# Two modulated transformer layers with differential and neighbourhood attention

A Trainium2 kernel in Tile, and a series of changes to it. Each change is traced through the code, then its result is given.

The kernel carries 768 tokens of width 1024, six tiles of 128 rows, through feed-forward and attention blocks joined by gated residual updates. Operands are split into a high and a low float32r part, and `mm3` accumulates three of their products in PSUM tiles from `psum_g` and `psum_y`. After each block, ScalarE sums squares of the result, GpSimd raises the mean plus `EPS` to the power -0.5, and VectorE applies the gate in `gated` and the scale in the residual update of `rest`. `Main` and `Attention` hand out SBUF slots by tag, and Python generators interleave the tracing of modulation, normalisation and matmul work. Tile derives every semaphore from the accesses to tiles and frees a slot after the last accessor of its tile.

## The inputs

The reference program's inputs, by name, type and shape:

~~~text
x: float32 [1, 512, 1024]
c: float32 [1, 1024]
ctx: float32 [1, 256, 1024]
c_ctx: float32 [1024]
ada_w: float32 [2, 1024, 9216]
ada_b: float32 [2, 9216]
norm_g: float32 [2, 6, 1024]
ffn_w_in: float32 [2, 2, 1024, 5632]
ffn_w_out: float32 [2, 2, 2816, 1024]
da_w_in: float32 [1, 1024, 3072]
da_w_out: float32 [1, 1024, 1024]
da_lambda: float32 [1, 4, 64]
da_subln_g: float32 [1, 128]
na_w_in: float32 [1, 1024, 3072]
na_w_out: float32 [1, 1024, 1024]
na_rpb: float32 [1, 16, 15, 31]
rw_mu: float32 [0, 6, 1024]
rw_w_in: float32 [0, 1024, 3072]
rw_w_out: float32 [0, 1024, 1024]
rw_w0: float32 [0, 2, 1024]
rw_w1: float32 [0, 2, 1024, 64]
rw_w2: float32 [0, 2, 64, 1024]
rw_a0: float32 [0, 2, 1024]
rw_a1: float32 [0, 2, 1024, 64]
rw_a2: float32 [0, 2, 64, 1024]
rw_g1: float32 [0, 1024, 160]
rw_g2: float32 [0, 160, 1024]
rw_k_k: float32 [0, 1024]
rw_k_a: float32 [0, 1024]
rw_r_k: float32 [0, 16, 64]
rw_ln_g: float32 [0, 1024]
rw_ln_b: float32 [0, 1024]
~~~

## The kernel

This version passes the check below. Parts that the changes do not touch are left out, as marked.

~~~python
import math
from contextlib import ExitStack
import concourse.bass as bass
import concourse.tile as tile
from concourse import mybir
from concourse.masks import make_identity
from concourse._compat import with_exitstack
STAGE = 0
F32 = mybir.dt.float32
F32R = mybir.dt.float32r
BF16 = mybir.dt.bfloat16
AF = mybir.ActivationFunctionType
ALU = mybir.AluOpType
AX = mybir.AxisListType
PSUM = bass.MemoryType.PSUM
DRAM = bass.MemoryType.DRAM
P = 128
D = 1024
KC = D // P
DFF = 2816
NF = DFF // P
NCTX = 256
NLAT = 512
NTOK = NCTX + NLAT
NT = NTOK // P
EPS = 1e-6
LAM_INIT = 0.8 - 0.6 * math.exp(-0.3 * 0)
SWAP16 = [i ^ 16 for i in range(32)]
EARLY = (6, 6, 6, 6)
LATE = (5, 5)
# ... lines 31 to 38 left out
MODLAG = 3
W1 = (4, 4, 4, 4)
W2 = ((2, 2), (2, 2), (2, 2), (2, 2))
SUMV = (2, 2, 2, 2)
EPOOL = (0, 1, 0, 1)
SPLITU = (0, 0, 1, 0)
EVAC = "AA"
JUNK = 1
START = "DAD"
LEAD = (1, 1, 2)
PASSES = ((0, 0), (0, 1), (1, 0))
@with_exitstack
def kernel_body(
# ... lines 52 to 70 left out
):
    nc = tc.nc
    const = ctx.enter_context(tc.tile_pool(name="const", bufs=1))
    wpool = ctx.enter_context(tc.tile_pool(name="wpool", bufs=3))
    upool = ctx.enter_context(tc.tile_pool(name="upool", bufs=1))
    psg = ctx.enter_context(tc.tile_pool(name="psg", bufs=2, space=PSUM))
    psy = ctx.enter_context(tc.tile_pool(name="psy", bufs=3, space=PSUM))
    dram = ctx.enter_context(tc.tile_pool(name="dram", bufs=1, space=DRAM))
    ident = const.tile([P, P], F32, name="ident")
    make_identity(nc, ident)
    meanmat = const.tile([P, P], F32, name="meanmat")
    nc.vector.memset(meanmat, 1.0 / 128.0)
    mhalf = const.tile([P, 1], F32, name="mhalf")
    nc.vector.memset(mhalf, -0.5)
    epsc = const.tile([P, 1], F32, name="epsc")
    nc.vector.memset(epsc, EPS)
    pick = const.tile([P, 32], F32, name="pick")
    nc.vector.memset(pick, 0.0)
    nc.vector.memset(pick[:, 0:1], 1.0)
    sel = const.tile([P, 2], F32, name="sel")
    nc.vector.reduce_sum(sel, ident.rearrange("p (q r) -> p r q", q=4)[:, 0:2, :], axis=AX.X)
    uhi = ulo = None
    def new_u(name):
        nonlocal uhi, ulo
        uhi = upool.tile([P, KC, NTOK], F32R, tag="uhi", name=name + "uh")
        ulo = upool.tile([P, KC, NTOK], F32R, tag="ulo", name=name + "ul")
    hdram = [dram.tile([P, D], F32, name=f"hd{t}") for t in range(NT)]
    odram = [dram.tile([P, NTOK], F32, name=f"od{u}") for u in range(KC)]
    hdr = [[dram.tile([P, NTOK], F32, name=f"hr{i}_{f}") for f in range(NF)] for i in range(2)]
    pdr = [[dram.tile([P, 2, 384], F32, name=f"pr{i}_{g}") for g in range(max(EARLY[i], EARLY[i + 2]))] for i in range(2)]
    mdram = [[dram.tile([2, D], F32, name=f"md{l}_{m}") for m in range(9)] for l in range(2)]
    def psum_g(name):
        return psg.tile([P, 512], F32, tag="g", name=name)
    def psum_y(name):
        return psy.tile([P, 2 * 512], F32, tag="y", name=name)
    def wraw(shape, name):
        return wpool.tile(shape, F32, tag="raw", name=name)
    def split(src, shape, name, dst=None, eng=nc.vector):
        if dst is None:
            hi = wpool.tile(shape, F32R, tag="whi", name=name + "h")
            lo = wpool.tile(shape, F32R, tag="wlo", name=name + "l")
        else:
            hi, lo = dst
        nc.scalar.copy(hi, src)
        eng.tensor_tensor(out=lo, in0=src, in1=hi.bitcast(F32), op=ALU.subtract)
        return hi, lo
    def mm3(ps, lhs, rhs, first=True, last=True):
        for n, (i, j) in enumerate(PASSES):
            nc.tensor.matmul(ps, lhsT=lhs[i], rhs=rhs[j], start=first and n == 0, stop=last and n == 2)
    svec = const.tile([P, 5 * KC], F32, name="svec")
# ... lines 121 to 124 left out
    mcol = const.tile([P, 2, KC, 2], F32, name="mcol")
    s32 = const.tile([P, KC, 32], F32, name="s32")
# ... lines 127 to 130 left out
    def mod_combine(m, sb, ps, gg):
        nc.vector.tensor_tensor(out=sb, in0=ps, in1=sb, op=ALU.add)
        if m % 3 == 1:
            nc.vector.tensor_tensor(out=sb, in0=sb, in1=gg, op=ALU.mult)
        elif m % 3 == 2:
            nc.vector.scalar_tensor_tensor(sb, sb, 1.0 if m == 5 else 0.5, gg, ALU.mult, ALU.mult)
    def mods_direct(pool, m, hf):
# ... lines 138 to 150 left out
        row = pool.tile([P, 512], F32, tag="araw", name=f"mr{nm}")
# ... lines 152 to 163 left out
        yield
    def by_cols(eng, dst, src, k0, n, j):
        tt = nc.vector.tensor_tensor if eng == "D" else nc.gpsimd.tensor_tensor
        if eng == "A":
            for k in range(n):
                b, a = (mcol[:, m, k0 + k, j : j + 1] for m in range(2))
                nc.scalar.activation(dst[:, k], src[:, k], AF.Identity, scale=a, bias=b)
            return
        b, a = (mcol[:, m, k0 : k0 + n, j : j + 1].to_broadcast([P, n, P]) for m in range(2))
        tt(out=dst, in0=src, in1=a, op=ALU.mult)
        tt(out=dst, in0=dst, in1=b, op=ALU.add)
    def turned(pool, t, h, name):
        un = pool.tile([P, D], F32, tag="yn", name=f"un{t}")
        r = rstd_of(pool, h, un, name)
        nc.scalar.activation(un, h, AF.Copy, scale=r)
        ps = psum_y(name + "T").rearrange("p (k n) -> p k n", k=KC)
        for k in range(KC):
            nc.tensor.transpose(ps[:, k, :], un[:, k * P : (k + 1) * P], ident)
        return ps
    def mods_steps(pool, l, m, both):
        for hf in range(2):
            c = slice(hf * 512, hf * 512 + 512)
            nm = f"{l}{m}{hf}"
            accs = [pool.tile([P, 512], F32, tag=f"acc{j}", name=f"acc{j}_{nm}") for j in range(2 if both else 1)]
            for k in range(KC):
                w = pool.tile([P, 512], F32, tag="araw", name=f"ar{nm}{k}")
# ... lines 190 to 202 left out
            bb = pool.tile([P, n], F32, tag="araw", name=f"mb{nm}")
            gg = pool.tile([P, n], F32, tag="araw", name=f"mg{nm}") if m % 3 else None
            def spread(dst, row):
                for j in range(nj):
                    src = bass.AP(tensor=row.tensor, offset=row.offset, ap=[[n, 4 // nj], [0, 32], [1, n]])
                    nc.sync.dma_start(dst[P // nj * j : P // nj * (j + 1), :], src)
# ... lines 209 to 227 left out
    def rows_for(pool, l, m, kinds, tag, rows):
        for j in kinds:
            if (tag, j) not in rows:
                r = pool.tile([P, D], F32, tag=f"{tag}0" if j == 0 else "R1", name=f"{tag}{j}_{l}{m}")
                nc.sync.dma_start(r, mdram[l][m][j].partition_broadcast(P))
                rows[tag, j] = r
    def kind(t):
        return 1 if t < 2 else 0
    def rstd_of(pool, src, junk, name, by_act=False):
        ss = pool.tile([P, 1], F32, tag="ss", name=name + "s", bufs=4)
        nc.scalar.activation(junk, src, AF.Square, scale=1.0 / 32.0, accum_out=ss)
        r = pool.tile([P, 1], F32, tag="rs", name=name + "r", bufs=4)
        if by_act:
            nc.scalar.activation(r, ss, AF.Ln, bias=epsc)
            nc.scalar.activation(r, r, AF.Exp, scale=-0.5)
            return r
        nc.gpsimd.tensor_scalar(r, ss, 1.0, EPS, ALU.mult, ALU.add)
        nc.gpsimd.tensor_tensor(out=r, in0=r, in1=mhalf, op=ALU.pow)
        return r
# ... lines 247 to 258 left out
    def to_sums(pool, t, first, un, ps, sums, name):
# ... lines 260 to 269 left out
        ta = pool.tile([P, 2, 4, P], F32, tag="R1", name=name + "ta")
        tb = pool.tile([P, 2, 4, P], F32, tag="R1", name=name + "tb")
# ... lines 272 to 291 left out
        yield
    def u_rows(pool, tiles, hs, uns, rows, pss, name, sums=None, rs=None, split_u=False):
        rs = rs or []
        n_t = len(tiles)
# ... lines 296 to 315 left out
    def load_h(pool, t, src, name):
        h = pool.tile([P, D], F32, tag="h", name=name)
        nc.sync.dma_start(h, src)
        return h
    class Work:
        def __init__(self):
            self.gens = []
        def add(self, g):
            self.gens.append(g)
        def step(self, n=1):
            for _ in range(n):
                while self.gens:
                    try:
                        next(self.gens[0])
                        break
                    except StopIteration:
                        self.gens.pop(0)
        def until(self, done):
            while self.gens and not done <= finished:
                self.step()
        def drain(self):
            while self.gens:
                self.step()
    def accumulate(ys, tiles, hT, w, first, last):
        for n, t in enumerate(tiles):
            for hf in range(2):
                c = slice(hf * 512, hf * 512 + 512)
                for q, (i, j) in enumerate(PASSES):
                    nc.tensor.matmul(
                        ys[n][:, c], lhsT=hT[i][:, n * P : (n + 1) * P], rhs=w[j][:, c],
                        start=first and q == 0, stop=last and q == 2,
                    )
    late = []
    def late_step(n=1):
        for _ in range(n):
            while late:
                if next(late[0], "end") == "end":
                    late.pop(0)
                else:
                    break
    def sums_for(pool, sets, name, f):
        n = len(sets[1]) * P
        return {
            "t1": sets[0][0], "t2": sets[1][0], "vector": SUMV[f] > 1,
            "T": [pool.tile([P, 3, 4, n], F32R, tag=f"T{x}", name=f"{name}T{x}") for x in "hl"],
        }
    class FirstGemm:
        def __init__(self, pool, l, j, sets, name, lead=False):
            self.lead = {g: self.early_a(g, g) for g in range(2)} if lead else {}
            self.pool, self.nm, self.w = pool, name, ffn_w_in[l, j]
# ... lines 366 to 377 left out
        def load(self, i):
            if i >= len(self.items) or i in self.raws:
                return
            kind_, g, x = self.items[i]
            nm = f"{self.nm}r{i}"
            if kind_ == "E":
                if g in self.lead:
                    r = [self.pool.tile([P, KC, P], F32, tag="R1", name=f"{nm}{x}") for x in range(2)]
                else:
                    r = wraw([P, 2, KC, P], nm).rearrange("p x k n -> x p k n")
                for x in range(2):
                    c = x * DFF + g * 256
                    nc.sync.dma_start(r[x], self.w[:, c : c + P].rearrange("(k p) n -> p k n", p=P))
            else:
                r = wraw([P, KC, 256], nm)
                c = x * DFF + g * 256
                nc.sync.dma_start(r, self.w[:, c : c + 256].rearrange("(k p) n -> p k n", p=P))
            self.raws[i] = r
        def prep(self, i):
# ... lines 397 to 400 left out
            if kind_ == "E":
                for x in range(2):
                    dst = None
                    if g in self.lead:
                        if x == 0:
                            o = pool.tile([P, 2, 2, KC, P], F32R, tag="T" + "hl"[g], name=f"{nm}s")
# ... lines 407 to 412 left out
            s12 = pool.tile([P, 2, 4, P], F32, tag="s12", name=nm + "s12")
            s34 = pool.tile([P, 2, 4, P], F32, tag="s34", name=nm + "s34")
# ... lines 415 to 422 left out
            else:
                ops["p1"] = pool.tile([P, self.n], F32, tag="p1", name=nm + "p")
# ... lines 425 to 430 left out
            ops["A22"] = [pool.tile([P, 4, P], F32R, tag="a22" + y, name=nm + "d" + y) for y in "hl"]
            split(a22, None, "", ops["A22"])
            yield
        def step(self, i, n=1):
            if i >= len(self.items):
                return
            if i not in self.preps:
                self.preps[i] = self.prep(i)
            pump(self.preps[i], n)
        def start(self):
            self.load(0)
            self.load(1)
            self.step(0)
        def prod(self, ps, a, b):
            for k in range(4):
                mm3(ps, [x[:, k, :] for x in a], [x[:, k, :] for x in b], k == 0, k == 3)
        def cols(self, t, k0):
            c = slice(t * P, t * P + self.n)
            return uhi[:, k0 : k0 + 4, c], ulo[:, k0 : k0 + 4, c]
        def early_a(self, i, g):
            n, pool, nm = self.n, self.pool, f"{self.nm}e{g}"
            a = self.ops[i]
            p1 = pool.tile([P, 2, 384], F32, tag="p1", name=nm + "p")
# ... lines 454 to 461 left out
        def early_b(self, i, g):
# ... lines 463 to 465 left out
            sa = [pool.tile([P, 384], F32, tag="hf", name=f"{nm}s{x}")[:, 0:n] for x in range(2)]
# ... lines 467 to 477 left out
        def group(self, i, kind_, g, x, work):
            n, pool, nm = self.n, self.pool, f"{self.nm}{'ab'[x]}{g}"
            o = self.ops[i]
            S = [[y[:, q] for y in o[s]] for s in ("S12", "S34") for q in (0, 1)]
            T = [[y[:, q] for y in self.sums["T"]] for q in range(3)]
            nx = lambda m=1: self.step(i + 1, m)
            add = lambda out, a, b: nc.vector.tensor_tensor(out=out, in0=a, in1=b, op=ALU.add)
            if x == 0:
                self.sa = pool.tile([P, 2, 2 * n], F32, tag="sa", name=nm + "sa")
            sa = self.sa
            c = [sa[:, y, :] if x == 0 else pool.tile([P, 2 * n], F32, tag=f"c{y}", name=f"{nm}c{y}") for y in range(2)]
            u2 = pool.tile([P, n], F32, tag="u2", name=nm + "u")
            nx()
            XY = psum_y(nm + "X")
            X, Y = XY[:, 0:n], XY[:, 512 : 512 + n]
# ... lines 493 to 495 left out
            if kind_ == "F":
                nc.scalar.copy(u2, X)
                V = psum_g(nm + "V")[:, 0:n]
# ... lines 499 to 505 left out
            ZW = psum_y(nm + "Z")
            Z, W = ZW[:, 0:n], ZW[:, 512 : 512 + n]
# ... lines 508 to 514 left out
            Z = psum_g(nm + "Z2")[:, 0:n]
# ... lines 516 to 521 left out
            W = psum_g(nm + "W2")[:, 0:n]
# ... lines 523 to 534 left out
            work.step(1)
        def run(self, more, work):
            pool = self.pool
            self.load(0)
# ... lines 539 to 556 left out
    def second_gemm(pool, src, w_out, sets, nk, name, l, m_gate, nxt, more, work, rate, load_src, h_in=False):
# ... lines 558 to 561 left out
        ST = 2
        def blocks_of(order):
            return [order[:ST]] + [[k] for k in order[ST:-ST]] + [order[-ST:]]
# ... lines 565 to 582 left out
        def load_o(q):
            if q >= len(seq) or q in hraw:
                return
            si, k = seq[q]
            n = len(sets[si]) * P
            c0 = sets[si][0] * P
            h = pool.tile([P, 384], F32, tag="hf", name=f"{name}h{si}{k}")
            nc.sync.dma_start(h[:, 0:n], src[k][:, c0 : c0 + n])
            hraw[q] = h
        def prep(q):
# ... lines 593 to 600 left out
            hh = [pool.tile([P, 384], F32R, tag="h" + y, name=f"{name}h{y}{si}{k}") for y in "hl"]
# ... lines 602 to 612 left out
        for pi, (si, b, bi) in enumerate(plan):
# ... lines 614 to 616 left out
            if pi + 1 < len(plan):
                for _ in plan[pi + 1][1]:
                    prep(q)
                    q += 1
            elif nxt is not None and nxt[1] != 3:
                after = FirstGemm(pool, nxt[0], nxt[1] // 6, more[0], f"f{nxt[0]}{nxt[1] // 6}")
                after.start()
            if bi == nk // 4:
                for t in tiles:
                    hs[t] = load_h(pool, t, load_src(t), f"{name}i{t}")
            if last:
                need = {(l, m_gate)} | ({nxt, (nxt[0], nxt[1] + 1)} if nxt is not None else set())
                work.until(need)
                kinds = sorted({kind(t) for t in tiles})
                rows_for(pool, l, m_gate, kinds, "G", rows)
            st = []
            for n, t in enumerate(tiles):
                if bi == 0:
                    ys[t] = psum_y(f"{name}y{t}")
                for k in b:
                    hT, w = pend[si, k]
                    for hf in range(2):
                        c = slice(hf * 512, hf * 512 + 512)
                        for p_, (i, j) in enumerate(PASSES):
                            nc.tensor.matmul(
                                ys[t][:, c], lhsT=hT[i][:, n * P : (n + 1) * P], rhs=w[j][:, c],
                                start=bi == 0 and k == b[0] and p_ == 0, stop=last and k == b[-1] and p_ == 2,
                            )
                if last:
                    yn = pool.tile([P, D], F32, tag="yn", name=f"{name}n{t}")
                    st.append((yn, gated(pool, yn, ys[t], rows["G", kind(t)], f"{name}y{t}")))
            if last:
                g = rest(pool, tiles, ys, hs, st, l, nxt, rows, more, si, final, name, kinds)
                if final and (nxt is None or nxt[1] == 3):
                    for _ in g:
                        pass
                else:
                    late.append(g)
            else:
                late_step(3 if nk == KC else 1)
                work.step(rate[si])
        return after
    HELD = 6
    def out_ahead(l, w_out, sets, done):
        tiles = sets[0]
        n = len(tiles) * P
        c0, c1 = tiles[0] * P, sets[1][0] * P
        nm = f"oa{l}"
        spare = upool.tile([P, KC * NTOK], F32, tag="ulo", name=nm + "p")
        part = spare[:, 0 : len(tiles) * D].rearrange("p (t d) -> p t d", d=D)
        stage = spare[:, 3 * D : 3 * D + (HELD + 2) * n].rearrange("p (u n) -> p u n", n=n)
        done["part"] = part
        for u in range(HELD):
            nc.sync.dma_start(stage[:, u], odram[u][:, c0 : c0 + n])
        for u in range(2):
            nc.sync.dma_start(stage[:, HELD + u], odram[u][:, c1 : c1 + n])
        raws = []
        for q in range(HELD // 2):
            raws.append(wraw([P, 2, D], f"{nm}r{q}"))
            nc.sync.dma_start(raws[q], w_out[q * 256 : q * 256 + 256, :].rearrange("(j p) n -> p j n", p=P))
        yield 9
        o = upool.tile([P, 2, HELD + 2, n], F32R, tag="uhi", name=nm + "o")
# ... lines 679 to 695 left out
    def outproj(pool, l, w_out, sets, nxt, more, ahead):
# ... lines 697 to 701 left out
        def load(q):
            if q >= len(seq) or q in oraw:
                return
            si, k = seq[q]
            if k // 2 not in raws:
                raws[k // 2] = wraw([P, 2, D], f"{name}r{k}")
                nc.sync.dma_start(
                    raws[k // 2], w_out[k // 2 * 256 : k // 2 * 256 + 256, :].rearrange("(j p) n -> p j n", p=P)
                )
            oraw[q] = None
            if q < 2:
                return
            oraw[q] = pool.tile([P, 384], F32, tag="hf", name=f"{name}h{q}")[:, 0:n]
            nc.sync.dma_start(oraw[q], odram[k][:, sets[si][0] * P : sets[si][0] * P + n])
        def prep(q):
            if q >= len(seq):
                return
            si, k = seq[q]
            load(q)
            if k not in wcache:
                wcache[k] = split(raws[k // 2][:, k % 2, :], [P, D], f"{name}w{k}")
            if q < 2:
                hh = ahead["next"][q]
            else:
                hh = [pool.tile([P, 384], F32R, tag="h" + y, name=f"{name}h{y}{q}")[:, 0:n] for y in "hl"]
# ... lines 727 to 730 left out
        def finish(si, ys):
            tiles = sets[si]
            kinds = sorted({kind(t) for t in tiles})
            rows_for(pool, l, 5, kinds, "G", rows)
            st = []
            for t in tiles:
                yn = pool.tile([P, D], F32, tag="yn", name=f"{name}n{t}")
                st.append((yn, gated(pool, yn, ys[t], rows["G", kind(t)], f"{name}y{t}")))
            late.append(
                rest(pool, tiles, ys, hs, st, l, nxt, rows, more, si, si == 1, name, kinds)
            )
        def mm(ps, q, i, c, first, last):
            hh, w = ops[q]
            mm3(ps, [x[:, i * P : (i + 1) * P] for x in hh], [x[:, c] for x in w], first, last)
        halves = (slice(0, 512), slice(512, 1024))
        ys = {t: psum_y(f"{name}y{t}") for t in sets[1]}
        after = None
        prep(0)
        q = 0
        while q < len(seq):
            si, k = seq[q]
            if si == 0:
                prep(q + 1)
                for i, t in enumerate(sets[0]):
                    hs[t] = load_h(pool, t, hdram[t], f"{name}i{t}")
                for i, t in enumerate(sets[0]):
                    for c in halves:
# ... lines 758 to 764 left out
                continue
            if q == len(seq) - 2:
                prep(q + 1)
                for t in sets[1]:
                    hs[t] = load_h(pool, t, hdram[t], f"{name}i{t}")
                if nxt is not None:
                    after = FirstGemm(pool, nxt[0], nxt[1] // 6, more[0], f"f{nxt[0]}{nxt[1] // 6}")
                    after.start()
                for i, t in enumerate(sets[1]):
                    for z in (q, q + 1):
                        for c in halves:
                            mm(ys[t][:, c], z, i, c, False, z == q + 1)
                finish(1, ys)
                break
            prep(q + 1)
            for i, t in enumerate(sets[1]):
                for c in halves:
                    mm(ys[t][:, c], q, i, c, q == 0, False)
            late_step(LATE[l])
            q += 1
        return after
    def gated(pool, yn, y, g, name):
        junk = pool.tile([P, D], BF16, tag="junk", name=name + "j")
        r = rstd_of(pool, y, junk, name)
        nc.vector.tensor_tensor(out=yn, in0=y, in1=g, op=ALU.mult)
        return r
    def rest(pool, tiles, ys, hs, st, l, nxt, rows, more, si, final, name, kinds):
        rs = []
        yns = [x[0] for x in st]
        if nxt is not None:
            rows_for(pool, nxt[0], nxt[1] + 1, kinds, "A", rows)
            rows_for(pool, nxt[0], nxt[1], kinds, "B", rows)
        for n, t in enumerate(tiles):
            cut = D // 2 if nxt is None and final and n == len(tiles) - 1 else D
            for z in range(0, D, cut):
                z = slice(z, z + cut)
                nc.vector.scalar_tensor_tensor(hs[t][:, z], yns[n][:, z], st[n][1], hs[t][:, z], ALU.mult, ALU.add)
                if nxt is None:
                    nc.sync.dma_start(out[(t - 2) * P : (t - 1) * P, z], hs[t][:, z])
            if nxt is not None:
                nc.sync.dma_start(hdram[t], hs[t])
                if n == 0:
                    rs.append(rstd_of(pool, hs[t], yns[n], f"{name}_{t}"))
            yield
        if nxt is not None:
            sums = None
            if si == 0:
                new_u(name)
            if nxt[1] != 3 and si == 1:
                sums = more[1] = sums_for(pool, more[0], name, 2 * nxt[0] + nxt[1] // 6)
            pss = [ys[t] for t in tiles] if final else [None] * len(tiles)
            yield from u_rows(pool, tiles, [hs[t] for t in tiles], yns, rows, pss, name, sums, rs, SPLITU[2 * nxt[0] + nxt[1] // 6] if nxt[1] != 3 and si else 2 * (nxt[1] == 3 and si))
    def raw_cols(w, c0, nm):
        r = wraw([P, KC, 256], nm)
        nc.sync.dma_start(r, w[:, c0 : c0 + 256].rearrange("(k p) n -> p k n", p=P))
        return r
    def v_steps(pool, w, p2, nm, got, whole=False):
        raw = raw_cols(w, 2 * D + p2 * 256, f"{nm}rv{p2}")
        parts = [split(raw[:, 4 * q : 4 * q + 4, :], [P, 4, 256], f"{nm}wv{p2}{q}") for q in range(2)]
        vh = pool.tile([P, NT, 256], F32 if whole else F32R, tag="vh", name=f"{nm}vh{p2}", bufs=2)
        vl = None if whole else pool.tile([P, NT, 256], F32R, tag="vl", name=f"{nm}vl{p2}", bufs=2)
# ... lines 826 to 843 left out
    def project(wp, lo, n, nm, evac):
        ps = psum_g(nm)
        for k in range(KC):
            mm3(ps[:, 0:n], [x[:, k, :] for x in wp], (uhi[:, k, lo : lo + n], ulo[:, k, lo : lo + n]), k == 0, k == KC - 1)
            if n > 256 and k == KC // 2 - 1:
                yield
        evac(ps[:, 0:n])
        yield
    def pump(gen, n):
        for _ in range(n):
            if next(gen, "end") == "end":
                return
    def stacked(pool, got, x, c0, name):
        hi, lo = got[x]
        st = pool.tile([P, 2, NTOK], F32R, tag=f"{x}st", name=name, bufs=2)
        for j in range(2):
            rows = slice(64 * j, 64 * j + 64)
            nc.sync.dma_start(st.bitcast(F32)[0:64, j, c0:], hi.bitcast(F32)[rows, c0:])
            nc.sync.dma_start(st.bitcast(F32)[64:128, j, c0:], (lo if x == "q" else hi).bitcast(F32)[rows, c0:])
        got[x + "st"] = st
    def score_mm(ps, got, j, qc, kc):
        rows = slice(64 * j, 64 * j + 64)
        nc.tensor.matmul(ps, lhsT=got["qst"][:, j, qc], rhs=got["kst"][:, j, kc], start=True, stop=False)
        nc.tensor.matmul(ps, lhsT=got["q"][0][rows, qc], rhs=got["k"][1][rows, kc], start=False, stop=True)
# ... lines 868 to 884 left out
        def fill(n, need=0):
            nonlocal filler
            while n > 0 or ready[0] < need:
                x = next(filler, None)
                if x is None:
                    return
                if x < 0:
                    ready[0] = -x
                n -= x > 0
# ... lines 894 to 899 left out
        def act(op, sl, st_=None):
            if op in "123":
                pump(hist[int(op) - 1], 1)
            elif op in "abc":
                pump(hist["abc".index(op)], 9)
# ... lines 905 to 930 left out
    def diff_attention(pool, ahead):
        w = da_w_in
        cs = pool.tile([P, 2, NLAT], F32, name="rope", bufs=1)
        nc.sync.dma_start(cs, rope_cs)
        gsub = const.tile([P, 1], F32, name="gsub")
        nc.sync.dma_start(gsub, da_subln.rearrange("(p o) -> p o", o=1))
        nc.vector.tensor_scalar(gsub, gsub, 1.0 - LAM_INIT, None, ALU.mult)
        lv = pool.tile([P, 4, 64], F32, name="lv", bufs=1)
        nc.sync.dma_start(lv, da_lambda.rearrange("a d -> (a d)").partition_broadcast(P).rearrange("p (a d) -> p a d", a=4))
        lp = pool.tile([P, 2, 64], F32, name="lp", bufs=1)
        lv2 = lv.rearrange("p (b c) d -> p b c d", c=2)
        nc.vector.tensor_tensor(out=lp, in0=lv2[:, :, 0, :], in1=lv2[:, :, 1, :], op=ALU.mult)
        ls = pool.tile([P, 2], F32, name="ls", bufs=1)
        nc.vector.reduce_sum(ls, lp, axis=AX.X)
        nc.scalar.activation(ls, ls, AF.Exp)
        lam = const.tile([P, 2], F32, name="lam")
# ... lines 947 to 949 left out
        def roped(wp, scale, u, x, got):
            nm = f"da{x}{u}"
            hi = pool.tile([P, NTOK], F32R, tag=f"{x}h", name=nm + "h", bufs=1 if x == "k" else 2)
            lo = pool.tile([P, NTOK], F32R, tag=f"{x}l", name=nm + "l", bufs=1 if x == "q" else 2)
            got[x] = (hi, lo)
            def plain(ps):
                c = slice(0, NCTX)
                nc.scalar.activation(hi[:, c], ps, AF.Copy, scale=scale)
                nc.vector.scalar_tensor_tensor(lo[:, c], ps, scale, hi[:, c].bitcast(F32), ALU.mult, ALU.subtract)
            def rotated(ps):
                c = slice(NCTX, NTOK)
                raw = pool.tile([P, NLAT], F32, tag="rp", name=nm + "r", bufs=3)
                nc.scalar.activation(raw, ps, AF.Copy, scale=scale)
                sw = pool.tile([P, NLAT], F32, tag="rp", name=nm + "s", bufs=3)
                nc.vector.stream_shuffle(sw, raw, SWAP16)
                nc.gpsimd.tensor_tensor(out=raw, in0=raw, in1=cs[:, 0, :], op=ALU.mult)
                nc.vector.tensor_tensor(out=sw, in0=sw, in1=cs[:, 1, :], op=ALU.mult)
                nc.vector.tensor_tensor(out=raw, in0=raw, in1=sw, op=ALU.add)
                split(raw, None, "", (hi[:, c], lo[:, c]))
# ... lines 969 to 973 left out
        def qk(u, xs="qk"):
# ... lines 975 to 978 left out
            for x, scale in (("q", 0.125), ("k", 1.0)):
# ... lines 980 to 982 left out
                if u == 0 and x == "k":
                    dst = [pool.tile([P, KC, P], F32R, tag=f"pt{y}", name=f"dawk0{y}", bufs=2) for y in range(2)]
                wp = split(raws[x][:, :, e * P : (e + 1) * P], [P, KC, P], f"daw{x}{u}", dst)
                yield from roped(wp, scale, u, x, made[u])
        def vs(p2):
            yield from v_steps(pool, w, p2, "da", made[2 * p2])
            made[2 * p2 + 1]["v"] = made[2 * p2]["v"]
        def scores(u, sl):
# ... lines 991 to 994 left out
            z = pool.tile([P, 2, 2], F32, tag="z", name=nm + "z", bufs=3)
            neg = pool.tile([P, 2, 2], F32, tag="neg", name=nm + "n", bufs=3)
            pss = [psum_y(nm + f"s{j}") for j in range(2)]
            ex = {}
            for j in range(2):
# ... lines 1000 to 1003 left out
                for i in range(len(tiles)):
                    src = pss[j][:, i * nk : (i + 1) * nk]
                    nc.vector.reduce_max(neg[:, i, j : j + 1], src, axis=AX.X, negate=True)
                    ex[i, j] = pool.tile([P, NTOK], F32, tag="ex", name=nm + f"e{i}{j}", bufs=4)
# ... lines 1008 to 1019 left out
        def values(u, sl, ps, p):
            qp = (sl + 1) // 2
            nkt = 2 if sl == 0 else 6
            if sl in (0, 1, 3):
                made[u]["pt"] = [
                    pool.tile([P, 6, 256], F32R, tag=f"pt{x}", name=f"pt{x}{u}{qp}", bufs=2) for x in range(2)
# ... lines 1026 to 1038 left out
            if qp == 0:
                made[u]["sq"] = pool.tile([P, NTOK], F32, tag="sq", name=f"sq{u}", bufs=1)
                made[u]["oo"] = pool.tile([P, NTOK], F32, tag="oo", name=f"oo{u}", bufs=1)
# ... lines 1042 to 1060 left out
    def neighbourhood(pool, ahead):
        w = na_w_in
        neg = pool.tile([P, 7, P], F32, name="nneg", bufs=1)
# ... lines 1064 to 1068 left out
        def plain(wp, scale, u, x, regions, got):
            nm = f"na{x}{u}"
            hi = pool.tile([P, NTOK], F32R, tag=f"{x}h", name=nm + "h", bufs=1 if x == "k" else 2)
            lo = pool.tile([P, NTOK], F32R, tag=f"{x}l", name=nm + "l", bufs=1 if x == "q" else 2)
            got[x] = (hi, lo)
            for (c0, n) in regions:
                c = slice(c0, c0 + n)
                def evac(ps):
                    nc.scalar.activation(hi[:, c], ps, AF.Copy, scale=scale)
                    nc.vector.scalar_tensor_tensor(lo[:, c], ps, scale, hi[:, c].bitcast(F32), ALU.mult, ALU.subtract)
                yield from project(wp, c0, n, nm + f"p{c0}", evac)
            stacked(pool, got, x, regions[0][0], nm + "st")
        raws = {}
        made = [dict() for _ in range(8)]
        def qk(u, xs="qk"):
            e = u % 2
            if e == 0:
                for x in xs:
                    raws[x] = raw_cols(w, "qk".index(x) * D + u * P, f"nar{x}{u}")
            for x, scale, regions in (("q", 0.125, [(NCTX, NLAT)]), ("k", 1.0, [(0, NCTX), (NCTX, NLAT)])):
                if x not in xs:
                    continue
                wp = split(raws[x][:, :, e * P : (e + 1) * P], [P, KC, P], f"naw{x}{u}")
                yield from plain(wp, scale, u, x, regions, made[u])
        def vs(p2):
            yield from v_steps(pool, w, p2, "na", made[2 * p2], True)
            made[2 * p2 + 1]["v"] = made[2 * p2]["v"]
        def bias_of(head):
            bp = pool.tile([P, 265], F32, tag="bp", name=f"bp{head}", bufs=2)
            nc.sync.dma_start(bp, rpb_pad[head])
            bias = pool.tile([P, 7, P], F32, tag="bias", name=f"bias{head}", bufs=4)
            for m, dl in enumerate((0, 1, -1, 0, 1, -1, 0)):
                base = bp[:, 16 * (dl + 1) : 16 * (dl + 1) + 1]
                view = bass.AP(tensor=base.tensor, offset=base.offset, ap=[list(base.ap[0]), [31, 8], [1, 16]])
                nc.gpsimd.tensor_tensor(
                    out=bias[:, m, :].rearrange("p (a b) -> p a b", a=8), in0=view,
                    in1=neg[:, m, :].rearrange("p (a b) -> p a b", a=8), op=ALU.add,
                )
            return bias
        biases = {}
        def scores(u, sl):
            b, j = divmod(sl, 2)
            head = 2 * u + j
            for x in (head, head + 2) if sl > 3 else (head,):
                if x < 16 and x not in biases:
                    biases[x] = bias_of(x)
            bias = biases[head]
            nm = f"na{head}{b}"
            ps = psum_y(nm + "s")
            ex = pool.tile([P, 640], F32, tag="ex", name=nm + "e", bufs=4)
            m2 = pool.tile([P, 2], F32, tag="m2", name=nm + "m", bufs=4)
            nl = count[b] * P
            qc = slice(NCTX + b * P, NCTX + (b + 1) * P)
            kc = NCTX + first[b] * P
            score_mm(ps[:, 512 - nl : 512], made[u], j, qc, slice(kc, kc + nl))
            score_mm(ps[:, 512:768], made[u], j, qc, slice(0, 256))
            nc.vector.tensor_tensor(
                out=ps[:, 512 - nl : 512], in0=ps[:, 512 - nl : 512],
                in1=bias[:, masks[b] : masks[b] + count[b], :].rearrange("p a b -> p (a b)"), op=ALU.add,
            )
            src = ps[:, 512 - nl : 768]
            nc.vector.reduce_max(m2[:, 0:1], src, axis=AX.X, negate=True)
            e = ex[:, 0 : nl + 256]
            nc.scalar.activation(e, src, AF.Exp, bias=m2[:, 0:1], accum_out=m2[:, 1:2])
            nc.vector.reciprocal(m2[:, 1:2], m2[:, 1:2])
            nc.vector.tensor_scalar(e, e, m2[:, 1:2], None, ALU.mult)
            return ps, e
        def values(u, sl, ps, e):
            b, j = divmod(sl, 2)
            half = b // 2
            if b % 2 == 0:
                made[u]["pt", j, half] = pool.tile([P, 5, 256], F32, tag=f"npt{j}{half}", name=f"npt{u}{j}{half}", bufs=1)
            pt = made[u]["pt", j, half]
            qo = slice(b % 2 * P, b % 2 * P + P)
            nb = count[b]
            at = 2 + first[b] - half
            tp = ps[:, 0 : 5 * P].rearrange("p (b n) -> p b n", b=5)
            for n in range(nb + 2):
                to = n + at if n < nb else n - nb
                nc.tensor.transpose(tp[:, to, :], e[:, n * P : (n + 1) * P], ident)
            for z in [slice(0, at + nb)] if at == 2 else [slice(0, 2), slice(at, at + nb)]:
                (nc.scalar.copy if EVAC[j] == "A" else nc.vector.tensor_copy)(pt[:, z, qo], tp[:, z, :])
            yield
            if sl % 4 < 3:
                return
            if half == 0:
                made[u]["av"] = psum_g(f"nav{u}")
            av = made[u]["av"]
            for kt in range(5):
                c0, n = (0, 256) if kt < 2 else cover[half][kt - 2]
                for i in range(2):
                    vc = u % 2 * P + i * 64
                    key = kt if kt < 2 else kt + half
                    nc.tensor.matmul(
                        av[64 * i : 64 * i + 64, half * 256 + c0 : half * 256 + c0 + n],
                        lhsT=made[u]["v"][0][:, key, vc : vc + 64], rhs=made[u]["pt", i, half][:, kt, c0 : c0 + n],
                        start=kt == 0, stop=kt == 4,
                    )
            if half == 1:
                oo = pool.tile([P, NLAT], F32, tag="oo", name=f"oo{u}", bufs=2)
# ... lines 1169 to 1172 left out
    def mods(pool, l, ms):
        for m in ms:
            work.add(mods_steps(pool, l, m, l == 0 or m < 5))
    class Main:
        PERM = (
            ("f", (("hf", 2), ("hh", 3), ("hl", 3), ("p1", 2), ("s12", 1), ("s34", 1), ("a22h", 1), ("a22l", 1))),
            ("a", (("acc0", 1), ("acc1", 1), ("araw", 3), ("junk", JUNK))),
            ("t", (("Th", 1), ("Tl", 1))),
        )
        OVER = {
            "post": (("h", 3), ("yn", 3), ("G0", 1), ("A0", 1), ("B0", 1), ("R1", 2), ("ss", 4), ("rs", 4)),
            "mid": (("sa", 2), ("c0", 1), ("c1", 1), ("u2", 2)),
        }
        def __init__(self, name):
            self.name, self.n, self.stack, self.kind = name, 0, ExitStack(), None
        def __enter__(self):
            self.stack.__enter__()
            self.homes = {}
            for suffix, tags in self.PERM:
                p = self.stack.enter_context(tc.tile_pool(name=self.name + suffix, bufs=1, reuse_waits="tile"))
                self.homes.update({t: (p, b) for t, b in tags})
            self.top = None
            self.overlay("post")
            return self
        def overlay(self, kind_):
            if self.kind == kind_:
                return
            if self.top is not None:
                self.top.__exit__(None, None, None)
            self.top = ExitStack()
            self.top.__enter__()
            self.n += 1
            p = self.top.enter_context(tc.tile_pool(name=f"{self.name}o{self.n}", bufs=1, reuse_waits="tile"))
            self.kind = kind_
            self.over = {t: (p, b) for t, b in self.OVER[kind_]}
        def __exit__(self, *a):
            self.top.__exit__(None, None, None)
            self.stack.__exit__(*a)
        def tile(self, shape, dt, tag=None, name=None, bufs=None):
            p, b = self.homes.get(tag) or self.over[tag]
            return p.tile(shape, dt, tag=tag, name=name, bufs=b)
    class Attention:
        FIRST = {"rp": 0, "bp": 0, "qh": 1, "ql": 1, "kh": 1, "kl": 1}
        def __init__(self, name):
            self.name, self.stack = name, ExitStack()
        def __enter__(self):
            self.stack.__enter__()
            self.pools = [
                self.stack.enter_context(tc.tile_pool(name=self.name + x, bufs=2, reuse_waits="tile")) for x in "rqv"
            ]
            return self
        def __exit__(self, *a):
            self.stack.__exit__(*a)
        def tile(self, shape, dt, tag=None, **k):
            return self.pools[self.FIRST.get(tag, 2)].tile(shape, dt, **({"tag": tag} if tag else {}), **k)
    full = ((0, 1, 2), (3, 4, 5))
    lat = ((2, 3), (4, 5))
    def ffn(pool, l, j, sets, first, mine, nxt, more, work, src=None):
        first.run(mine, work)
        return second_gemm(
            pool, hdr[first.slot], ffn_w_out[l, j], sets, NF, f"f{l}{j}", l, 6 * j + 2, nxt, more, work, W2[2 * l + j],
            src or (lambda t: hdram[t]),
        )
    def nxt_(st, x):
        return x if stage > st else None
    def hin_of(t):
        return hin[t * P : (t + 1) * P, :]
    stage = STAGE or 6
    with Main("m0") as mp:
        first = FirstGemm(mp, 0, 0, full, "f00", lead=True)
        nc.vector.tensor_scalar(ucol[:, 1], ucol[:, 1], 1.0, None, ALU.add)
        nc.vector.tensor_tensor(out=ucol[:, 1], in0=ucol[:, 1], in1=ucol[:, 2], op=ALU.mult)
        turns = []
        new_u("in")
        def half_u(hf):
            ks = slice(4 * hf, 4 * hf + 4)
            tmps = []
            for t in full[0]:
                tmps.append(mp.tile([P, 4, P], F32, tag="GAB"[t] + "0", name=f"ut{t}{hf}"))
                by_cols(START[t], tmps[t], turns[t][:, ks], 4 * hf, 4, kind(t))
            for t in full[0]:
                c = slice(t * P, (t + 1) * P)
                split(tmps[t], None, "", (uhi[:, ks, c], ulo[:, ks, c]))
        for hf in range(2):
            for m in range(2):
                g = mods_direct(mp, m, hf)
                next(g)
                if (hf, m) == (0, 0):
                    hs = [load_h(mp, t, hin_of(t), f"in{t}") for t in full[0]]
                elif (hf, m) == (0, 1):
                    turns += [turned(mp, t, h, f"in{t}") for t, h in zip(full[0], hs)]
                    first.load(0)
                    first.step(0, 2)
                elif (hf, m) == (1, 1):
                    pump(first.lead[0], LEAD[0])
                    next(g)
                    first.load(1)
                    first.step(1, 2)
                pump(g, 9)
            if hf:
                pump(first.lead[0], LEAD[1])
                pump(first.lead[1], LEAD[2])
            half_u(hf)
        more = [full, None]
        more[1] = sums_for(mp, full, "in", 0)
        def second():
            hs = [load_h(mp, t, hin_of(t), f"in{t}") for t in full[1]]
            yield
            for t, h in zip(full[1], hs):
                tp = turned(mp, t, h, f"in{t}")
                yield
                us = mp.tile([P, KC, P], F32, tag="AB"[t % 2] + "0", name=f"us{t}")
                by_cols("D", us, tp, 0, KC, 0)
                yield
                yield from to_sums(mp, t, t - 3, None, us, more[1], f"in_{t}")
        late.append(second())
        mods(mp, 0, (2, 3, 4, 5, 6, 7))
        ffn(mp, 0, 0, full, first, more, nxt_(1, (0, 3)), None, work, hin_of)
        work.drain()
    if stage > 1:
# ... lines 1293 to 1295 left out
        with Main("m1") as mp:
            more = [full, None]
            g = outproj(mp, 0, da_w_out, full, nxt_(2, (0, 6)), more, done)
            if stage > 2:
# ... lines 1300 to 1323 left out
def kernel(**inputs):
# ... lines 1325 to 1368 left out
    args = [
        nc.dram_tensor(k, a.shape, mybir.dt.from_np(a.dtype), kind="ExternalInput").ap() for k, a in arrays.items()
    ]
    n_out = NTOK if STAGE else NLAT
    args.append(nc.dram_tensor("out_0", (n_out, D), F32, kind="ExternalOutput").ap())
# ... lines 1374 to 1377 left out
    def unpermute(a):
        return a.reshape(4, 8, 16, D).transpose(1, 0, 2, 3).reshape(NLAT, D)
# ... lines 1380 to 1383 left out
~~~

## The check

Each version is built for the chip and then run in the instruction-level simulator with its race detector on. The run must end, and the outputs must be finite and agree with the reference within bounds. A version can fail by a data race (a PSUM bank conflict among them), a semaphore race, a deadlock, NaN or inf, wrong values, a read of memory that it has not written, or a refusal by the build. The simulator fills memory that was never written with NaN and refuses most reads of bytes that still belong to an earlier tile. Tile gives a tile its slot at its first write; tiles of one tag take their slots in the order in which the code first writes them, while other ready work may be reordered; a deadlock over slots is found when the kernel is built.

## Change 1, to the kernel above

This one passes the check and is taken as given; a later change starts from it.

~~~diff
--- before.py
+++ after.py
@@ -43,9 +43,8 @@
 EPOOL = (0, 1, 0, 1)
 SPLITU = (0, 0, 1, 0)
 EVAC = "AA"
-JUNK = 1
 START = "DAD"
-LEAD = (1, 1, 2)
+LEAD = (2, 1, 2)
 PASSES = ((0, 0), (0, 1), (1, 0))
 @with_exitstack
 def kernel_body(
@@ -644,9 +643,12 @@
                             )
                 if last:
                     yn = pool.tile([P, D], F32, tag="yn", name=f"{name}n{t}")
-                    st.append((yn, gated(pool, yn, ys[t], rows["G", kind(t)], f"{name}y{t}")))
+                    st.append((yn, rstd_of(pool, ys[t], yn, f"{name}y{t}"), t))
+                    if n:
+                        gate(st[n - 1], ys, rows)
             if last:
-                g = rest(pool, tiles, ys, hs, st, l, nxt, rows, more, si, final, name, kinds)
+                gate(st[-1], ys, rows)
+                g = rest(pool, tiles, ys, hs, [x[0] for x in st], l, nxt, rows, more, si, final, name, kinds)
                 if final and (nxt is None or nxt[1] == 3):
                     for _ in g:
                         pass
@@ -735,9 +737,12 @@
             st = []
             for t in tiles:
                 yn = pool.tile([P, D], F32, tag="yn", name=f"{name}n{t}")
-                st.append((yn, gated(pool, yn, ys[t], rows["G", kind(t)], f"{name}y{t}")))
+                st.append((yn, rstd_of(pool, ys[t], yn, f"{name}y{t}"), t))
+                if len(st) > 1:
+                    gate(st[-2], ys, rows)
+            gate(st[-1], ys, rows)
             late.append(
-                rest(pool, tiles, ys, hs, st, l, nxt, rows, more, si, si == 1, name, kinds)
+                rest(pool, tiles, ys, hs, [x[0] for x in st], l, nxt, rows, more, si, si == 1, name, kinds)
             )
         def mm(ps, q, i, c, first, last):
             hh, w = ops[q]
@@ -783,25 +788,20 @@
             late_step(LATE[l])
             q += 1
         return after
-    def gated(pool, yn, y, g, name):
-        junk = pool.tile([P, D], BF16, tag="junk", name=name + "j")
-        r = rstd_of(pool, y, junk, name)
-        nc.vector.tensor_tensor(out=yn, in0=y, in1=g, op=ALU.mult)
-        return r
-    def rest(pool, tiles, ys, hs, st, l, nxt, rows, more, si, final, name, kinds):
+    def gate(st, ys, rows):
+        yn, r, t = st
+        nc.vector.scalar_tensor_tensor(yn, ys[t], r, rows["G", kind(t)], ALU.mult, ALU.mult)
+    def rest(pool, tiles, ys, hs, yns, l, nxt, rows, more, si, final, name, kinds):
         rs = []
-        yns = [x[0] for x in st]
         if nxt is not None:
             rows_for(pool, nxt[0], nxt[1] + 1, kinds, "A", rows)
             rows_for(pool, nxt[0], nxt[1], kinds, "B", rows)
         for n, t in enumerate(tiles):
-            cut = D // 2 if nxt is None and final and n == len(tiles) - 1 else D
-            for z in range(0, D, cut):
-                z = slice(z, z + cut)
-                nc.vector.scalar_tensor_tensor(hs[t][:, z], yns[n][:, z], st[n][1], hs[t][:, z], ALU.mult, ALU.add)
-                if nxt is None:
-                    nc.sync.dma_start(out[(t - 2) * P : (t - 1) * P, z], hs[t][:, z])
-            if nxt is not None:
+            nc.vector.tensor_tensor(out=hs[t], in0=hs[t], in1=yns[n], op=ALU.add)
+            if nxt is None:
+                dst = out[(t - 2) * P : (t - 1) * P, :] if STAGE == 0 else out[t * P : (t + 1) * P, :]
+                nc.sync.dma_start(dst, hs[t])
+            else:
                 nc.sync.dma_start(hdram[t], hs[t])
                 if n == 0:
                     rs.append(rstd_of(pool, hs[t], yns[n], f"{name}_{t}"))
@@ -1096,7 +1096,7 @@
         def bias_of(head):
             bp = pool.tile([P, 265], F32, tag="bp", name=f"bp{head}", bufs=2)
             nc.sync.dma_start(bp, rpb_pad[head])
-            bias = pool.tile([P, 7, P], F32, tag="bias", name=f"bias{head}", bufs=4)
+            bias = pool.tile([P, 7, P], F32, tag="bias", name=f"bias{head}", bufs=2)
             for m, dl in enumerate((0, 1, -1, 0, 1, -1, 0)):
                 base = bp[:, 16 * (dl + 1) : 16 * (dl + 1) + 1]
                 view = bass.AP(tensor=base.tensor, offset=base.offset, ap=[list(base.ap[0]), [31, 8], [1, 16]])
@@ -1176,7 +1176,7 @@
     class Main:
         PERM = (
             ("f", (("hf", 2), ("hh", 3), ("hl", 3), ("p1", 2), ("s12", 1), ("s34", 1), ("a22h", 1), ("a22l", 1))),
-            ("a", (("acc0", 1), ("acc1", 1), ("araw", 3), ("junk", JUNK))),
+            ("a", (("acc0", 1), ("acc1", 1), ("araw", 3), ("ahi", 1), ("alo", 1))),
             ("t", (("Th", 1), ("Tl", 1))),
         )
         OVER = {
@@ -1264,10 +1264,9 @@
                     first.load(0)
                     first.step(0, 2)
                 elif (hf, m) == (1, 1):
-                    pump(first.lead[0], LEAD[0])
-                    next(g)
                     first.load(1)
                     first.step(1, 2)
+                    pump(first.lead[0], LEAD[0])
                 pump(g, 9)
             if hf:
                 pump(first.lead[0], LEAD[1])
~~~

## Change 2, on top of change 1

~~~diff
--- before.py
+++ after.py
@@ -1096,7 +1096,7 @@
         def bias_of(head):
             bp = pool.tile([P, 265], F32, tag="bp", name=f"bp{head}", bufs=2)
             nc.sync.dma_start(bp, rpb_pad[head])
-            bias = pool.tile([P, 7, P], F32, tag="bias", name=f"bias{head}", bufs=2)
+            bias = pool.tile([P, 7, P], F32, tag="bias", name=f"bias{head}", bufs=4)
             for m, dl in enumerate((0, 1, -1, 0, 1, -1, 0)):
                 base = bp[:, 16 * (dl + 1) : 16 * (dl + 1) + 1]
                 view = bass.AP(tensor=base.tensor, offset=base.offset, ap=[list(base.ap[0]), [31, 8], [1, 16]])
~~~

The change raises the `bufs` of the `bias` tag in `bias_of` from two to four. Two things are to be checked: whether four slots cover every bias tile that `scores` still has to read when it requests the one for `head + 2`, and whether the pool that holds `bias` fits in SBUF with two more tiles of that shape beside its other tags.

Head `2u + j` is read at four values of `sl`, the last being 6 for `j` 0 and 7 for `j` 1. At `sl` 4 of unit `u` the tiles of `2u` and `2u + 1` still have reads ahead, and `2u + 2` is requested; at `sl` 5 so is `2u + 3`. Those are four tiles for four slots. The tile of `2u + 2` takes over from `2u - 2`, whose last read is at `sl` 6 of unit `u - 1`, so the request waits on no read that follows it.

A `[P, 7, P]` F32 tile is 3,584 bytes per partition, so two more add 7,168. `bias` becomes 14,336 bytes, and the printed tiles of all three `Attention` pools in `neighbourhood` come to about 110,200. `wpool` has 3 × (8,192 + 4,096 + 4,096) = 49,152 and `upool` 2 × 24,576 = 49,152; the printed `const` tiles add about 2,500. The sum is near 211,000, and the Trainium skill's SBUF page gives about 208 KiB, 212,992 bytes, as usable. The kernel at the top prints this same `bias` line beside these same tags.

Verdict: it passes the check.

Result: the version passed the check.

## Change 3, to the kernel above

~~~diff
--- before.py
+++ after.py
@@ -1264,10 +1264,9 @@
                     first.load(0)
                     first.step(0, 2)
                 elif (hf, m) == (1, 1):
-                    pump(first.lead[0], LEAD[0])
-                    next(g)
                     first.load(1)
                     first.step(1, 2)
+                    pump(first.lead[0], LEAD[0])
                 pump(g, 9)
             if hf:
                 pump(first.lead[0], LEAD[1])
~~~

The change moves `pump(first.lead[0], LEAD[0])` after `first.load(1)` and `first.step(1, 2)` and drops the separate `next(g)` before them. Two things are to be checked: whether tiles of shared tags such as `R1`, `p1` and `g` are still first written in an order in which each slot's earlier readers can finish, and whether `pump(g, 9)` alone completes `mods_direct` before `half_u` reads its results.

At `(1, 1)` the generator `g` has taken one step when `first.lead[0]` is pumped, and it takes its second step afterwards; the edit keeps both facts. Tiles of those two generators in `g` therefore keep their order. What moves ahead is `load(1)` with `step(1, 2)`. `load(1)` takes two `R1` tiles, a tag with two slots, and still follows `load(0)` and `step(0, 2)` from `(0, 1)`; no printed step of `prep(0)` lies between the old and new positions. The operand tile of group 1 has tag `Tl`, while `early_a` works from `self.ops[0]`, in `Th`, and a `p1` tile. `p1` has two slots: `lead[0]` comes first, and the printed pump of `lead[1]` comes later, under `if hf:`.

The call `g = mods_direct(mp, m, hf)` is followed by one `next(g)`, and `pump(g, 9)` gives nine more steps, ten in all. The calls for `(0, 0)`, `(0, 1)` and `(1, 0)` get exactly ten, and `half_u(0)` already relies on the first two. The fourth now gets the same ten, with `pump(g, 9)` still traced before `half_u(hf)`.

Verdict: it passes the check.

Result: the version passed the check.

## Change 4, to the kernel above

~~~diff
--- before.py
+++ after.py
@@ -795,13 +795,11 @@
             rows_for(pool, nxt[0], nxt[1] + 1, kinds, "A", rows)
             rows_for(pool, nxt[0], nxt[1], kinds, "B", rows)
         for n, t in enumerate(tiles):
-            cut = D // 2 if nxt is None and final and n == len(tiles) - 1 else D
-            for z in range(0, D, cut):
-                z = slice(z, z + cut)
-                nc.vector.scalar_tensor_tensor(hs[t][:, z], yns[n][:, z], st[n][1], hs[t][:, z], ALU.mult, ALU.add)
-                if nxt is None:
-                    nc.sync.dma_start(out[(t - 2) * P : (t - 1) * P, z], hs[t][:, z])
-            if nxt is not None:
+            nc.vector.tensor_tensor(out=hs[t], in0=hs[t], in1=yns[n], op=ALU.add)
+            if nxt is None:
+                dst = out[(t - 2) * P : (t - 1) * P, :] if STAGE == 0 else out[t * P : (t + 1) * P, :]
+                nc.sync.dma_start(dst, hs[t])
+            else:
                 nc.sync.dma_start(hdram[t], hs[t])
                 if n == 0:
                     rs.append(rstd_of(pool, hs[t], yns[n], f"{name}_{t}"))
~~~

The change replaces the scaled, possibly split accumulate in `rest` with one `tensor_tensor` add of `yns[n]` into `hs[t]`, and selects the output rows by `STAGE`. Two things are to be checked: whether `yns[n]` as left by `gated` already carries the factor `st[n][1]`, and whether `dst` names the right rows of `out` for every `t` that reaches it with `nxt` equal to `None`.

`gated` obtains `r` from `rstd_of`, then issues `nc.vector.tensor_tensor(out=yn, in0=y, in1=g, op=ALU.mult)` and returns `r`. So `yn` holds `y * g`, and `st` holds the pair `(yn, r)`. `rstd_of` squares with `scale=1.0 / 32.0`, so its sum over 1024 columns is the mean square, and `r` is that mean plus `EPS` to the power -0.5. The removed line was where `st[n][1]` multiplied `yns[n]`. The new add reads only `hs[t]` and `yns[n]`, and no printed line reads `st[n][1]` any more. Each row of `hs[t]` becomes `h + y * g` in place of `h + r * y * g`.

`STAGE` is 0, so `dst` is `out[(t - 2) * P : (t - 1) * P, :]`; tiles 2 to 5 cover rows 0 to 511 of the 512, and for the last tile one full-width store replaces two halves. That place holds.

`second_gemm` and `outproj` both end in `rest`, so every block adds an unnormalised update, and `hdram[t]` passes it on. Accesses stay ordered and written; the values in `out` are wrong.

Verdict: it gives wrong values.

Result: the version gave wrong values.

~~~text
output 0 (1, 512, 1024): relative error 5.672e-01 (under 2e-2 is asked for); farthest at (0, 335, 225): 9.789558410644531 for 4.033571243286133
~~~
